# A change to a kernel

A Trainium2 kernel in raw Bass. Each change is traced through the code before it is run; then its result is given, and at the end why.

## The inputs

From the reference program:

~~~python
D_MODEL = 1024
BATCH = 1
SEQ = 512
DEPTH = 2
CHUNK = 64
MEM_LEN = 256
N_MIXERS = 2
N_A = (DEPTH + 1) // 2
N_B = DEPTH // 2
D_LRU = D_MODEL // 2
LRU_BLOCKS = 8
LRU_BLK = D_LRU // LRU_BLOCKS
CONV_WIDTH = 4
LRU_C = 8.0
FOX_HEADS = 8
FOX_HD = 64
FOX_WIDTH = FOX_HEADS * FOX_HD
Q_BLOCK = 128
XA_HEADS = 4
XA_HD = 128
XA_WIDTH = XA_HEADS * XA_HD
D_FF = 4 * D_MODEL
EPS = 1e-6
NEG_INF = -1e30
D_RWKV = D_MODEL // 2
HEAD_SIZE = 64
N_HEADS = D_RWKV // HEAD_SIZE
D_DECAY_LORA = max(32, int(round(1.8 * D_MODEL ** 0.5 / 32)) * 32)
D_AAA_LORA = max(32, int(round(1.8 * D_MODEL ** 0.5 / 32)) * 32)
D_MV_LORA = max(32, int(round(0.7 * D_MODEL ** 0.5 / 32)) * 32)
D_GATE_LORA = max(32, int(round(0.6 * D_MODEL ** 0.8 / 32)) * 32)
D_POOL = D_MODEL // 2
POOL_WINDOWS = (2, 4, 8, 16)
N_POOL_GROUPS = len(POOL_WINDOWS)
POOL_GROUP = D_POOL // N_POOL_GROUPS
D_FF_2 = ((8 * D_MODEL // 3 + 255) // 256) * 256
N_IN = N_SHIFT + D_POOL + 2 * D_MODEL
def setup_inputs(seed=0):
    out = dict(first_inputs(seed))
    for name, value in second_inputs(seed + 1).items():
        if name != "x":
            out[name + "_2"] = value
    return out
def setup_inputs(seed=0):
    import zlib
    import numpy as np
    out = dict(_drawn_inputs(seed))
    spreads = {}
    factors = {'norm_mem': 8.0,
     'xa_q_gain': 8.0,
     'xa_k_gain': 8.0,
     'b_rgate': 8.0,
     'b_igate': 8.0,
     'fox_q_gain': 8.0,
     'fox_k_gain': 8.0,
     'norm1_g_2': 3.423,
     'v_down_2': 5.148,
     'mu_v_2': 8.0,
     'w_up_2': 8.0,
     'a0_2': 8.0,
     'a_up_2': 3.713,
     'v0_2': 41.435,
     'v_up_2': 5.525,
     'k_k_2': 35.336,
     'k_a_2': 5.481,
     'r_k_2': 2.855,
     'lnx_g_2': 7.761,
     'lnx_b_2': 64.0,
     'pool_scale_2': 5.754,
     'norm2_g_2': 7.276}
    for name, (base, spread) in spreads.items():
        noise = np.random.default_rng([zlib.crc32(name.encode()), seed]).standard_normal(out[name].shape)
        drawn = base * np.exp(spread * noise) if base else spread * noise
        out[name] = __import__('jax').numpy.asarray(drawn.astype(out[name].dtype))
    for name, factor in factors.items():
        out[name] = (out[name] * factor).astype(out[name].dtype)
    return out
~~~

## The kernel

This version passes the check below. Parts that the changes do not touch are left out, as marked.

~~~python
from contextlib import ExitStack
import concourse.bass as bass
from concourse import mybir
F32 = mybir.dt.float32
F32R = mybir.dt.float32r
ALU = mybir.AluOpType
ACT = mybir.ActivationFunctionType
AX = mybir.AxisListType
P = 128
D = 1024
T = 512
KT = D // P
NT = T // P
MEM = 256
MT_ = MEM // P
D_FF = 4096
# ... lines 17 to 21 left out
SLAB = 256
BANKS = 8
NORMS = 9
# ... lines 25 to 29 left out
SHIFT_TILES = 15
ADA_COLS = 192
N_MOD = 6 * D
# ... lines 33 to 38 left out
FF_TILES = 8
CHUNKS1 = D_FF // (FF_TILES * P)
# ... lines 41 to 44 left out
def vector_rows():
    tiles = [
# ... lines 47 to 62 left out
class Plan:
    def __init__(self):
        self.job = {}
        self.slab = {}
# ... lines 67 to 69 left out
    def add(self, *key):
        assert key not in self.job, key
        self.job[key] = self.n
        self.n += 1
# ... lines 74 to 77 left out
        self.slab[name, layer, s] = len(self.last)
# ... lines 79 to 81 left out
    def lin(self, name, layer, slabs, blocks=2):
        for s in range(slabs):
            self.slab_jobs(name, layer, s, blocks)
    def block(self, name, l, s, b):
        if b == 0:
            self.slab[name, l, s] = len(self.last)
            self.last.append(0)
        self.add(name, l, s, b)
        self.last[self.slab[name, l, s]] = self.n - 1
# ... lines 91 to 97 left out
                self.add("fox_o", l, j - 3)
    def attend(self, name, layer, units):
# ... lines 100 to 109 stand in the diff
                for t in range(4):
                    self.add("qT", t)
    def walk(self):
# ... lines 113 to 116 left out
        for l in range(2):
# ... lines 118 to 159 left out
            for c in range(CHUNKS1):
                for s in range(4):
                    self.slab_jobs("up", (l, c), s, 2)
                    if (c, s) == (0, 0):
# ... lines 164 to 174 stand in the diff
            for name in ("lw", "la") + (("lv",) if l else ()):
                for t in range(4):
# ... lines 177 to 261 left out
            for c, n in enumerate(CHUNKS2):
                for i in range(n // 2):
# ... lines 264 to 266 left out
                    self.lin("fu", (l, c, i), 1)
# ... lines 268 to 275 stand in the diff
        self.eng, self.sem, self.n = eng, sem, 0
    def mark(self, ins):
        self.n += 1
        ins.then_inc(self.sem, 1)
    def step(self, ins):
        self.mark(ins)
        self.settle()
    def settle(self):
        self.eng.wait_ge(self.sem, self.n)
def program(nc, d, out):
    plan = Plan()
    J = plan.job
    VEC = vector_rows()
    ctx = ExitStack()
    with ctx:
        def sb(name, shape, dt=F32, at=None):
            return (at or ctx).enter_context(nc.sbuf_tensor(name, shape, dt))
        def sem(name):
            return ctx.enter_context(nc.semaphore(name))
        psum = ctx.enter_context(nc.psum_tensor("psum", [P, BANKS, 512], F32))
        xT = sb("xT", [P, KT, T])
        SPARE = KT * FOX_H
        slabs = [sb(name, [P, SPARE + 2 * KT * SLAB], dt) for name, dt in (("raw", F32), ("whi", F32R), ("wlo", F32R))]
        raw, whi, wlo = (x[:, SPARE:].rearrange("p (g k n) -> p g k n", g=2, k=KT) for x in slabs)
# ... lines 300 to 302 left out
        ident = sb("ident", [P, P])
        ident2 = sb("ident2", [P, HD])
        mean_all = sb("mean_all", [P, P])
# ... lines 306 to 308 left out
        ones = sb("ones", [P, 8])
# ... lines 310 to 319 left out
        epst = sb("epst", [P, 2])
        cact = sb("cact", [P, 8])
        mod = sb("mod", [P, 2, 48])
        gmod = sb("gmod", [P, 4, 8])
        omm = sb("omm", [P, 31])
# ... lines 325 to 328 left out
        PC = sb("PC", [P, 4, T // CH])
# ... lines 330 to 342 stand in the diff
        e.close()
# ... lines 344 to 353 left out
        sb("between", [P, 9 * T], F32, e)
# ... lines 355 to 368 left out
        B = 4 * T
# ... lines 370 to 378 left out
        n_sq = carve(rest, B, 3, T)
        n_acc = carve(rest, B + 3 * T, T)
        n_rs = carve(rest, B + 4 * T, T)
        n_rstd = carve(rest, B + 5 * T, T)
        n_val = carve(rest, B + 6 * T, 3, T)
# ... lines 384 to 386 left out
        ada_acc = carve(rest, B + 9 * T + 2 * KT * ADA_COLS, N_MOD)
# ... lines 388 to 417 left out
        GL = carve(rest, o, 2, T)
        ST = carve(rest, o + 2 * T, 3, 4, HD)
        o += 2 * T + 3 * 4 * HD
        LA = carve(rest, o, T)
# ... lines 422 to 446 left out
        o_val = carve(ho, 0, KT, T)
        o_tok = carve(mo, 0, NT, D)
        made = {}
        def S(name):
            if name not in made:
                made[name] = ctx.enter_context(nc.semaphore(name))
            return made[name]
# ... lines 454 to 462 left out
        hi_done = S("hi_done")
        raw_used = S("raw_used")
        written = S("written")
# ... lines 466 to 468 left out
        ada_done = S("ada_done")
        block = ctx.enter_context(nc.Block())
        def V(name, i=0, rows=P):
            c = VEC[name][0] + i
            return vec[0:rows, c:c + 1]
        def bank(job):
            return psum[:, job % BANKS, :]
        def ready(eng, job, more=0):
            eng.wait_ge(written, job + 1 + more)
        def evacuated(eng, job, more=0):
            eng.wait_ge(bank_read[job % BANKS], job // BANKS + 1 + more)
        def vals(ni):
            return KT * sum(n not in RAW_NORMS for n in range(ni))
# ... lines 482 to 495 left out
        def rows(name, src, r=0, cols=slice(0, P)):
# ... lines 497 to 719 left out
        def _(act):
            q = Seq(act, S("act_seq"))
            def hi(g, c=0, slabs=0, last=None, jobs=0):
                if g >= len(plan.last):
                    return
                act.wait_ge(landed[g % 2], 16 * (g // 2 + 1) + 8 * slabs * c)
                if g >= 2:
                    act.wait_ge(written, (plan.last[g - 2] if last is None else last) + 1 + jobs * c)
                if g == plan.slab["v", 1, 1]:
                    act.activation(whi_wide, raw_wide, ACT.Copy).then_inc(hi_done, 1)
                else:
                    act.activation(whi[:, g % 2, :, :], raw[:, g % 2, :, :], ACT.Copy).then_inc(hi_done, 1)
            def free(ins, job):
                ins.then_inc(bank_read[job % BANKS], 1)
# ... lines 734 to 749 left out
            def norm_squares(ni, tiles=range(KT)):
                for t in tiles:
                    x_ready(act, ni, t)
                    if t >= 3:
                        act.wait_ge(S("norm_added"), 7 * (ni - 1) + max(1, t - 3))
                    act.activation(n_sq[:, t % 3, :], xT[:, t, :], ACT.Square).then_inc(S("norm_sq"), 1)
            def norm_root(ni):
# ... lines 757 to 767 stand in the diff
                    act.activation(hh[:, t, :], xT[:, t, :], ACT.Copy, scale=gain(t)).then_inc(S("norm_hi"), 1)
            def squares(sq, tiles):
                for i, x in enumerate(tiles):
# ... lines 771 to 776 left out
            def attention(name, l, units, base, parts, cols, o, between=None, fill=None):
                for i in range(units + STORE):
                    if i < units:
                        act.wait_ge(S("att_max"), base + i + 1)
# ... lines 781 to 827 left out
            for l in range(2):
                def mem_high(m):
                    for t in range(KT):
                        act.activation(memh[m][:, t, :], memT[:, t, :], ACT.Copy,
                                       scale=V("norm_mem", 8 * m + t)).then_inc(S("mem_hi"), 1)
# ... lines 833 to 915 left out
                else:
                    def token_heads(name, s, x):
                        for b in range(NT + 1):
# ... lines 919 to 924 left out
                            if b:
                                n, c = NT * x + b - 1, 8 * (b - 1) + 4 * s
                                act.wait_ge(S("head_sum"), n + 1)
                                act.activation(hn[:, 0, c:c + 4], hn[:, 0, c:c + 4], ACT.Sqrt, scale=1.0 / HD,
                                               bias=tk[:, 2, b - 1:b]).then_inc(S("head_root"), 1)
# ... lines 930 to 986 left out
                    def fox():
                        for j in range(PAIRS + 4):
                            if j < PAIRS:
                                n = P * (j % NT + 1)
                                for i in range(2):
# ... lines 992 to 995 left out
                                    free(act.activation(f_p[:, u % 6, 0:n], bank(J["fox_s", l, j, i])[:, 0:n], ACT.Exp,
                                                        bias=stat[:, 0, u % 6:u % 6 + 1],
# ... lines 998 to 1006 left out
                            if j >= 4:
                                b, h, t = J["fox_o", l, j - 4], (j - 4) // NT, (j - 4) % NT
                                ready(act, b)
                                act.activation(mh[:, h, t * P:(t + 1) * P], bank(b)[:, 0:P], ACT.Copy).then_inc(S("fox_hi"), 1)
# ... lines 1011 to 1022 left out
                for s in range(5):
                    if s < 4:
                        hi(plan.slab["wo", l, s] + 1)
# ... lines 1026 to 1031 stand in the diff
                        if cc == 0:
                            hi(g0 + i + 1)
                            if i == 0:
# ... lines 1035 to 1043 stand in the diff
                            m, j = 2 * i + b, J["up", (l, cc), i, b]
                            evacuated(act, j, 2 * c)
                            act.activation(mh[:, m, :], f_t[:, m % 2, :], ACT.Square).then_inc(hid_hi, 1)
                mlp1(0, 0)
# ... lines 1048 to 1061 stand in the diff
                    act.activation(dst, bank(j)[0:rows, :], ACT.Copy, scale=omm[0:rows, c:c + 1])\
                       .then_inc(S("shift_own"), 1)
                c0 = SHIFT_TILES * l
                def own_tiles(i, name, s, dst):
# ... lines 1066 to 1080 stand in the diff
                own_tiles(1, "k2", 0, K2)
                hi(plan.slab["k2", l, 1] + 1)
# ... lines 1083 to 1097 left out
                act.activation(X1, C2, ACT.Exp, scale=-KAPPA).then_inc(S("decays"), 1)
                act.activation(SG, SG, ACT.Exp, scale=-KAPPA).then_inc(S("decays"), 1)
                act.wait_ge(S("decays"), 3 * l + 2)
                act.activation(C2, C2, ACT.Exp, scale=KAPPA).then_inc(S("decays"), 1)
# ... lines 1102 to 1248 left out
                for s in range(5):
# ... lines 1250 to 1253 left out
                    for t in (2 * s - 2, 2 * s - 1) if s else ():
                        x_ready(act, ni, t)
                        act.activation(mh[:, t, :], xT[:, t, :], ACT.Copy, scale=gmod[:, 2 * l + 1, t:t + 1])\
                           .then_inc(S("raw_hi"), 1)
# ... lines 1258 to 1269 left out
                norm_hi(ni, (l, 24), range(4, KT))
                for b in range(2):
                    act.wait_ge(S("gate_bias"), 2 * l + 1)
# ... lines 1273 to 1278 stand in the diff
                        hi(g + 1)
                        for b in range(2):
# ... lines 1281 to 1285 left out
                    for b in range(2):
# ... lines 1287 to 1290 left out
                        act.activation(mh[:, m, :], f_v[:, m % 2, :], ACT.Copy).then_inc(hid_hi, 1)
                for c, n in enumerate(CHUNKS2):
                    for i in range(n // 2):
                        gated(c, i)
# ... lines 1295 to 1307 stand in the diff
            def free(ins, job):
                ins.then_inc(bank_read[job % BANKS], 1)
            def f32(x):
                return x.bitcast(F32)
            def lo(g, more=0):
                if g >= len(plan.last):
                    return
                dve.wait_ge(hi_done, g + 1 + more)
                if g == plan.slab["v", 1, 1]:
                    ins = dve.tensor_tensor(wlo_wide, raw_wide, f32(whi_wide), ALU.subtract)
                else:
                    ins = dve.tensor_tensor(wlo[:, g % 2, :, :], raw[:, g % 2, :, :], f32(whi[:, g % 2, :, :]), ALU.subtract)
                ins.then_inc(raw_used, 1)
# ... lines 1321 to 1323 left out
            def norm_sums(ni, tiles=range(1, KT)):
                for t in tiles:
                    dve.wait_ge(S("norm_sq"), 8 * (ni - 1) + t + 1)
                    if t == 1:
                        dve.tensor_tensor(n_acc, n_sq[:, 0, :], n_sq[:, 1, :], ALU.add).then_inc(S("norm_added"), 1)
# ... lines 1329 to 1364 stand in the diff
                    dve.scalar_tensor_tensor(hl[:, t, :], xT[:, t, :], gain(t), f32(hh[:, t, :]), ALU.mult, ALU.subtract)\
                       .then_inc(S("norm_lo"), 1)
            def head_norm(rs, l, first, i, parts, n=T):
# ... lines 1368 to 1394 left out
            def adaln(l):
                j = J["mod", l]
                ready(dve, j)
                c = VEC["ada_b_2"][0] + 48 * l
                free(dve.tensor_tensor(mod[:, l, :], bank(j)[:, 0:48], vec[:, c:c + 48], ALU.add), j)
                evacuated(dve, j)
                for i, name in enumerate(("norm1_g_2", "norm2_g_2")):
# ... lines 1402 to 1413 stand in the diff
                        j = J[name + "_s", l, i]
# ... lines 1415 to 1434 left out
                    if u >= 0:
                        j = J[name + "_o", l, u]
                        dve.wait_ge(S("att_hi"), base + u + 1)
# ... lines 1438 to 1487 left out
            for l in range(2):
# ... lines 1489 to 1683 left out
                for s in range(4):
# ... lines 1685 to 1689 left out
                    if s:
                        raw_lo(ni, lambda t: V("norm_mlp", 8 * l + t), (2 * s - 2, 2 * s - 1))
                        norm_sums(ni, range(max(1, 2 * s - 2), 2 * s))
                raw_lo(ni, lambda t: V("norm_mlp", 8 * l + t), (6, 7))
# ... lines 1694 to 1699 stand in the diff
                        lo(g0 + i + 1, 8 * c)
                        dve.wait_ge(ada_landed[i % 2], 16 * (16 * l + 4 * cc + i // 2 + 1) + 64 * c)
                        first = (8 * cc + i) * ADA_COLS
                        acc = ada_acc[:, bass.ds(c * (8 * ADA_COLS) + first, ADA_COLS)] if cc == 1 else ada_acc[:, first:first + ADA_COLS]
                        for k in range(KT):
# ... lines 1705 to 1707 left out
                            else:
                                dve.wait_ge(ada_done, a0 + 8 * i + k + 64 * c)
                                ins = dve.scalar_tensor_tensor(acc, w, cact[:, k:k + 1], acc, ALU.mult, ALU.add)
                            ins.then_inc(ada_done, 1)
# ... lines 1712 to 1715 left out
                        for b in range(2):
                            if i < 4:
# ... lines 1718 to 1726 left out
                                dve.tensor_tensor(ml[:, m, :], f_v[:, m % 2, :], f32(mh[:, m, :]), ALU.subtract)\
                                   .then_inc(hid_done, 1)
                            else:
# ... lines 1730 to 1752 stand in the diff
                    dve.wait_ge(S("shift_own"), SHIFT_TILES * l + shifted[0])
                    free(dve.scalar_tensor_tensor(dst[:, 1:T], bank(j)[0:rows, 0:T - 1], mu, dst[:, 1:T], ALU.mult, ALU.add), j)
                m0 = SHIFT_TILES * l
                def before_tiles(i, name, s, dst):
                    lo(plan.slab[name, l, s] + 1)
# ... lines 1758 to 1768 stand in the diff
                for s in range(2):
                    before_tiles(1, "k2", s, K2)
                evacuated(dve, J["k2", l, 1, 1])
                for t in range(4):
                    dve.tensor_scalar(KK[:, t, :], K2[:, t, :], V("k_k_2", 4 * l + t), None, ALU.mult).then_inc(S("kk_raw"), 1)
# ... lines 1774 to 1777 left out
                dve.tensor_tensor(SG, C2, SG, ALU.subtract).then_inc(S("cum_decay"), 1)
# ... lines 1779 to 1783 left out
                dve.reciprocal(hn[:, 1, :], hn[:, 0, :]).then_inc(S("kk_inv"), 1)
# ... lines 1785 to 1838 left out
                def state_step(m, c):
                    cc = 2 * m + c
# ... lines 1841 to 2018 left out
                    dve.sem_inc(S("gate_bias"), 1)
# ... lines 2020 to 2028 left out
                def gated(c, i):
# ... lines 2030 to 2043 left out
                    if (c, i) == (0, 0):
                        bias_of(1)
                        dve.wait_ge(S("gate_bias"), 2 * l + 2)
# ... lines 2047 to 2051 left out
                    for b in range(2):
                        m, j = 2 * i + b, J["fu", (l, c, i), 0, b]
                        dve.wait_ge(hid_hi, n0 + m + 1)
                        dve.tensor_tensor(ml[:, m, :], f_v[:, m % 2, :], f32(mh[:, m, :]), ALU.subtract).then_inc(hid_done, 1)
                for c, n in enumerate(CHUNKS2):
                    for i in range(n // 2):
                        gated(c, i)
                    for i in range(4):
                        lo(plan.slab["fd", (l, c), i] + 1)
                        for b in range(2):
                            j, t = J["fd", (l, c), i, b], 2 * i + b
# ... lines 2063 to 2075 stand in the diff
            def start(*key, c=0, jobs=0):
                j = J[key]
                assert j == todo[0], (key, j, todo)
                todo[0] += 1
                if j >= BANKS:
                    pe.wait_ge(bank_read[j % BANKS], j // BANKS + (jobs // BANKS) * c)
                return bank(j)
            def done(ins):
                ins.then_inc(written, 1)
# ... lines 2085 to 2088 left out
            def ahead(*key):
                j = J[key]
# ... lines 2091 to 2097 stand in the diff
                def tile(p, b, k):
                    w = (slice(0, P), g % 2, k, slice(b * P, (b + 1) * P))
                    last = k == (first - 1) % K
# ... lines 2101 to 2106 stand in the diff
                        before(k)
                        for b in range(blocks):
                            if beside and k:
                                beside(k - 1, b)
                            tile(banks[b], b, k)
                    return
                for b in range(blocks) if only is None else [only]:
                    p = start(name, layer, s, b, c=c, jobs=jobs)
                    for k in [*range(first, K), *range(first)]:
                        if beside:
                            beside(b, k)
                        tile(p, b, k)
            def linear_tokens(name, layer, s, operand, tiles, n=SLAB, before=None, beside=None, only=None):
# ... lines 2120 to 2130 left out
                if before:
                    banks = [start(name, layer, s, b) for b in range(tiles)]
# ... lines 2133 to 2143 left out
            def mean_square(ni):
                pe.wait_ge(S("norm_added"), 7 * ni)
                p = start("ms", ni)
                done(pe.matmul(p, mean_all[:, :], n_acc, start=True, stop=True))
            def normed(ni):
                return lambda k: pe.wait_ge(S("norm_lo"), 8 * ni + k + 1)
            def head_means(l, first, m, sq, n=T):
                for i in range(4):
# ... lines 2152 to 2163 stand in the diff
                return pe.matmul(p[:, XA_H * b + k:XA_H * b + k + 1], src[:, k, b * P:(b + 1) * P], mean_128[:, 0:1],
                                 start=True, stop=True)
            def attention(name, l, units, base, scores, turn, values, between=None, fill=None):
# ... lines 2167 to 2178 stand in the diff
                        done(values(u, start(name + "_o", l, u)))
                    if between and i == 2:
                        between()
# ... lines 2182 to 2196 left out
            for l in range(2):
# ... lines 2198 to 2383 left out
                def mlp1(cc, c):
                    n0 = 32 * l + 8 * cc
                    for s in range(4):
# ... lines 2387 to 2394 stand in the diff
                    mlp1(1, c)
# ... lines 2396 to 2409 stand in the diff
                for t in range(4):
                    p = start("lw", l, t)
                    done(pe.matmul(p, WA[0:HD, t * P:(t + 1) * P], LA[0:HD, :], start=True, stop=True))
# ... lines 2413 to 2447 left out
                def products(name, m, left, right):
                    ms = slice(m * P, (m + 1) * P)
# ... lines 2450 to 2700 left out
                for b in range(4):
# ... lines 2702 to 2708 left out
                    linear("pa", (l, b), 0, y, K=4, before=lambda k: pe.wait_ge(S("ya_lo"), 4 * l + k + 1))
                    linear("pb", (l, b), 0, (mh[:, 4:8, :], ml[:, 4:8, :]), K=4,
                           before=lambda k: evacuated(pe, J["pool", l, k]))
                for s in range(4):
                    linear("wo2", l, s, h, before=(lambda k: pe.wait_ge(S("mixed_lo"), 8 * l + k + 1)) if s == 0 else None)
# ... lines 2714 to 2731 stand in the diff
                    g, bias = plan.slab[name, (l, 0, 0), 0], bank(j)
                    def bias_tile(k, b):
                        w = (slice(0, P), g % 2, k, slice(b * P, (b + 1) * P))
# ... lines 2735 to 2746 left out
                for c, n in enumerate(CHUNKS2):
                    for i in range(n // 2):
                        if (c, i) != (0, 0):
                            linear("fg", (l, c, i), 0, h, before=normed(ni) if (c, i) == (0, 1) else None)
                            linear("fu", (l, c, i), 0, h)
# ... lines 2752 to 2760 stand in the diff
                done(ins)
# ... lines 2762 to 2782 left out
~~~

## The check

Each version is built for the chip and then run in the instruction-level simulator with its race detector on. The run must end, and the outputs must be finite and agree with the reference within bounds. A version can fail by a data race, a semaphore race, a deadlock, NaN or inf, wrong values, a read of memory that it has not written, or a refusal by the build. The simulator fills memory that was never written with NaN and refuses most reads of bytes that still belong to an earlier tile.

## Change 1, to the kernel above

~~~diff
--- before.py
+++ after.py
@@ -100,10 +100,10 @@
         for i in range(units + VALUES):
             if i < units:
                 self.add(name + "_s", layer, i)
-                if layer == 0:
-                    self.block(("memk", "memv")[i // 4], 1, i // 2 % 2, i % 2)
             if TURN <= i < units + TURN:
                 self.add(name + "_t", layer, i - TURN)
+            if layer == 0 and i < units:
+                self.block(("memk", "memv")[i // 4], 1, i // 2 % 2, i % 2)
             if i >= VALUES:
                 self.add(name + "_o", layer, i - VALUES)
             if layer and i == 2:
@@ -164,11 +164,13 @@
                         self.add("ms", 2 * l + 1)
                 self.lin("down", (l, c), 4)
         for l in range(2):
-            self.add("ms", 4 + 2 * l)
             if l == 0:
                 self.add("mod", 1)
+            self.add("ms", 4 + 2 * l)
+            self.add("rb", 4 + 2 * l)
             self.lin("lat", l, 1)
             self.lin("gl1", l, 1, 1)
+            self.add("lb", l)
             if l:
                 self.lin("vl", l, 1, 1)
             self.slab_jobs("k2", l, 0, 2)
@@ -268,8 +270,10 @@
                     if (c, i) == (0, 0):
                         self.add("fb", l, 1)
                 self.lin("fd", (l, c), 4)
+        for i in range(0, 8, 2):
+            self.add("outT", i)
         self.add("ms", 8)
-        for i in range(8):
+        for i in range(1, 8, 2):
             self.add("outT", i)
 class Seq:
     def __init__(self, eng, sem):
@@ -330,13 +334,15 @@
         shc = sb("shc", [P, 2, KT, 3], F32R)
         rtok = sb("rtok", [P, 2, NT])
         fbias = sb("fbias", [P, 2, 2])
+        lbias = sb("lbias", [P, 4])
+        shc1 = sb("shc1", [P, 2, KT, 3], F32R)
         hn = sb("hn", [P, 2, 32])
         tk = sb("tk", [P, 3, NT])
         bfb = sb("bfb", [P, FOX_H])
         xr = sb("xr", [P, 2, NT * XA_H])
         gqk = sb("gqk", [P, 2])
         lf = sb("lf", [P, 2, NT * FOX_H], F32R)
-        sb("padding", [P, 112])
+        sb("padding", [P, 60])
         e = ExitStack()
         hh = sb("hh", [P, KT, T], F32R, e)
         hl = sb("hl", [P, KT, T], F32R, e)
@@ -757,11 +763,16 @@
                 j = J["ms", ni]
                 ready(act, j)
                 free(act.activation(n_rs, bank(j), ACT.Sqrt, bias=epst[:, 0:1]), j)
-            def norm_hi(ni, shift=None, tiles=range(KT)):
+            def norm_hi(ni, shift=None, tiles=range(KT), front=None):
                 for t in tiles:
                     act.wait_ge(S("norm_val"), vals(ni) + t + 1)
+                    if front is not None and t < KT - 1:
+                        act.wait_ge(S("raw_read"), 7 * front + t + 1)
+                    elif front is not None:
+                        ready(act, J["gl1", front, 0, 0])
                     b = mod[:, shift[0], shift[1] + t:shift[1] + t + 1] if shift else 0.0
-                    act.activation(hh[:, t, :], n_val[:, t % 3, :], ACT.Identity, bias=b).then_inc(S("norm_hi"), 1)
+                    act.activation(hh[:, t, :], n_val[:, t % 3, :], ACT.Identity, bias=b)\
+                       .then_inc(S("norm_hi" if front is None else "front_hi"), 1)
             def raw_hi(ni, gain, tiles):
                 for t in tiles:
                     x_ready(act, ni, t)
@@ -1026,6 +1037,8 @@
                     if s:
                         raw_hi(ni, lambda t: V("norm_mlp", 8 * l + t), (2 * s - 2, 2 * s - 1))
                         norm_squares(ni, (2 * s - 2, 2 * s - 1))
+                def next_vector(t):
+                    return gmod[:, 0, t:t + 1] if l else V("norm_mix", 8 + t)
                 def mlp1(cc, c):
                     g0 = plan.slab["up", (l, cc), 0]
                     for i in range(8):
@@ -1035,9 +1048,9 @@
                                 norm_root(ni)
                         elif cc == CHUNKS1 - 1:
                             hi(g0 + i + 1)
-                            if l == 0 and i >= 5:
-                                raw_hi(2, lambda t: V("norm_mix", 8 + t), (2 * i - 10, 2 * i - 9))
-                                norm_squares(2, (2 * i - 10, 2 * i - 9))
+                            if i >= 5:
+                                raw_hi(2 * l + 2, next_vector, (2 * i - 10, 2 * i - 9))
+                                norm_squares(2 * l + 2, (2 * i - 10, 2 * i - 9))
                         else:
                             hi(g0 + i + 1, c, 8, J["up", (l, cc), 0, 0] + 2 * i - 1, 16)
                         for b in range(2) if i < 4 else ():
@@ -1048,14 +1061,26 @@
                 for c in loop(act, CHUNKS1 - 2):
                     mlp1(1, c)
                 mlp1(CHUNKS1 - 1, 0)
-                if l == 0:
-                    raw_hi(2, lambda t: V("norm_mix", 8 + t), (6, 7))
-                    norm_squares(2, (6, 7))
+                raw_hi(2 * l + 2, next_vector, (6, 7))
+                norm_squares(2 * l + 2, (6, 7))
             for l in range(2):
-                if l == 0:
-                    norm_squares(4)
-                norm_root(4 + 2 * l)
-                norm_hi(4 + 2 * l, (l, 0))
+                ni = 4 + 2 * l
+                act.activation(rtok[:, 1, :], rtok[:, 1, :], ACT.Sqrt)
+                hi(plan.slab["gl1", l, 0])
+                j = J["ms", ni]
+                ready(act, j)
+                free(act.activation(rtok[:, 0, :], bank(j)[:, 0:NT], ACT.Sqrt, bias=epst[:, 0:1]), j)
+                j = J["rb", ni]
+                ready(act, j)
+                free(act.activation(n_rstd, bank(j), ACT.Copy), j)
+                hi(plan.slab["gl1", l, 0] + 1)
+                norm_hi(ni, (l, 0), front=l)
+                def own_latent(x, c, dst, rows=P):
+                    act.wait_ge(S("latent_scaled"), 3 * l + x + 1)
+                    act.activation(n_sq[0:rows, x, :], n_sq[0:rows, x, :], ACT.Identity, bias=lbias[0:rows, x:x + 1])\
+                       .then_inc(S("latent_shifted"), 1)
+                    act.wait_ge(S("latent_shifted"), 3 * l + x + 1)
+                    act.activation(dst, n_sq[0:rows, x, :], ACT.Copy, scale=omm[0:rows, c:c + 1]).then_inc(S("shift_own"), 1)
                 def own_part(name, s, b, c, dst, rows=P):
                     j = J[name, l, s, b]
                     ready(act, j)
@@ -1066,15 +1091,14 @@
                     hi(plan.slab[name, l, s] + 1)
                     for b in range(2):
                         own_part(name, s, b, c0 + 4 * i + 2 * s + b, dst[:, 2 * s + b, :])
-                hi(plan.slab["lat", l, 0] + 1)
-                own_part("lat", 0, 0, c0 + 12, LA)
-                own_part("lat", 0, 1, c0 + 13, GL[:, 0, :])
-                hi(plan.slab["gl1", l, 0] + 1)
-                own_part("gl1", 0, 0, c0 + 14, GL[0:32, 1, :], 32)
+                evacuated(act, J["lb", l])
+                own_latent(0, c0 + 12, LA)
+                own_latent(1, c0 + 13, GL[:, 0, :])
+                own_latent(2, c0 + 14, GL[0:32, 1, :], 32)
                 if l:
                     hi(plan.slab["vl", l, 0] + 1)
                     own_part("vl", 0, 0, 2 * SHIFT_TILES, VL[0:32, :], 32)
-                evacuated(act, J["gl1", l, 0, 0])
+                act.wait_ge(S("latent_mixed"), 3 * l + 3)
                 act.activation(LA[0:HD, :], LA[0:HD, :], ACT.Tanh).then_inc(S("decay_latent"), 1)
                 act.activation(GL[:, 0, :], GL[:, 0, :], ACT.Sigmoid).then_inc(S("gate_latent"), 1)
                 act.activation(GL[0:32, 1, :], GL[0:32, 1, :], ACT.Sigmoid).then_inc(S("gate_latent"), 1)
@@ -1273,6 +1297,9 @@
                     act.activation(f_t[:, b, :], f_t[:, b, :], ACT.Silu, bias=fbias[:, 0, b:b + 1])\
                        .then_inc(S("first_gate"), 1)
                 ready(act, J["fb", l, 1])
+                def final_values(tiles):
+                    for t in tiles:
+                        act.activation(o_val[:, t, :], xT[:, t, :], ACT.Copy, scale=V("final_g_2", t)).then_inc(S("final_val"), 1)
                 def gated(c, i):
                     g, n0 = plan.slab["fg", (l, c, i), 0], 64 + 22 * l + 8 * c
                     if (c, i) != (0, 0):
@@ -1295,13 +1322,24 @@
                     for i in range(4):
                         hi(plan.slab["fd", (l, c), i] + 1)
                         if c == 2 and i:
+                            if l == 0:
+                                raw_hi(6, lambda t: gmod[:, 2, t:t + 1], (2 * i - 2, 2 * i - 1))
                             norm_squares(6 + 2 * l, (2 * i - 2, 2 * i - 1))
+                            if l:
+                                final_values((2 * i - 2, 2 * i - 1))
+                if l == 0:
+                    raw_hi(6, lambda t: gmod[:, 2, t:t + 1], (6, 7))
                 norm_squares(6 + 2 * l, (6, 7))
-            norm_root(8)
+                if l:
+                    final_values((6, 7))
+            j = J["ms", 8]
+            ready(act, j)
+            free(act.activation(tk[:, 0, :], bank(j)[:, 0:NT], ACT.Sqrt, bias=epst[:, 0:1]), j)
+            act.wait_ge(S("final_factor"), 1)
             for i in range(0, 8, 2):
                 j = J["outT", i]
                 ready(act, j)
-                free(act.activation(o_tok[:, i // 2, 0:T], bank(j), ACT.Copy), j)
+                free(act.activation(o_tok[:, i // 2, 0:T], bank(j), ACT.Copy, scale=tk[:, 1, i // 2:i // 2 + 1]), j)
         @block.vector
         def _(dve):
             q = Seq(dve, S("dve_seq"))
@@ -1329,36 +1367,26 @@
                     else:
                         dve.wait_ge(S("norm_added"), 7 * (ni - 1) + t - 1)
                         dve.tensor_tensor(n_acc, n_acc, n_sq[:, t % 3, :], ALU.add).then_inc(S("norm_added"), 1)
-            def norm(ni, gain, shift=None, slab=None):
-                evacuated(dve, J["ms", ni])
-                q.mark(dve.reciprocal(n_rstd, n_rs))
-                if slab is not None:
-                    lo(slab)
-                q.settle()
-                norm_apply(ni, gain, shift)
-            def norm_apply(ni, gain, shift=None, between=None):
+            def norm_apply(ni, gain, shift=None, between=None, front=None):
+                his, los, base = (S("norm_hi"), S("norm_lo"), 8 * ni) if front is None else (S("front_hi"), S("front_lo"), 8 * front)
                 for t in range(KT + 1):
                     if between:
                         between(t)
                     if t < KT:
-                        if 3 <= t and ni < 8:
-                            dve.wait_ge(S("norm_lo"), 8 * ni + t - 2)
-                        if ni < 8:
-                            dst = n_val[:, t % 3, :]
-                        else:
-                            dst = o_val[:, t, :]
-                        dve.scalar_tensor_tensor(dst, xT[:, t, :], gain(t), n_rstd, ALU.mult, ALU.mult)\
+                        if 3 <= t:
+                            dve.wait_ge(los, base + t - 2)
+                        dve.scalar_tensor_tensor(n_val[:, t % 3, :], xT[:, t, :], gain(t), n_rstd, ALU.mult, ALU.mult)\
                            .then_inc(S("norm_val"), 1)
-                    if t >= 1 and ni < 8:
+                    if t >= 1:
                         s = t - 1
-                        dve.wait_ge(S("norm_hi"), 8 * ni + s + 1)
+                        dve.wait_ge(his, base + s + 1)
                         if shift:
                             b = mod[:, shift[0], shift[1] + s:shift[1] + s + 1]
                             dve.scalar_tensor_tensor(hl[:, s, :], n_val[:, s % 3, :], b, f32(hh[:, s, :]),
-                                                     ALU.add, ALU.subtract).then_inc(S("norm_lo"), 1)
+                                                     ALU.add, ALU.subtract).then_inc(los, 1)
                         else:
                             dve.tensor_tensor(hl[:, s, :], n_val[:, s % 3, :], f32(hh[:, s, :]), ALU.subtract)\
-                               .then_inc(S("norm_lo"), 1)
+                               .then_inc(los, 1)
             def raw_lo(ni, gain, tiles):
                 for t in tiles:
                     dve.wait_ge(S("norm_hi"), 8 * ni + t + 1)
@@ -1402,12 +1430,15 @@
                     c = VEC[name][0] + 8 * l
                     q.mark(dve.scalar_tensor_tensor(gmod[:, 2 * l + i, :], mod[:, l, 8 + 24 * i:16 + 24 * i], 1.0,
                                                     vec[:, c:c + 8], ALU.add, ALU.mult))
-                q.mark(dve.tensor_copy(shc[:, l, :, 0], mod[:, l, 24:32]))
-                q.mark(dve.memset(rtok[:, :, :], 1.0))
+                if l == 0:
+                    q.mark(dve.memset(rtok[:, :, :], 1.0))
+                for sh, c in ((shc, 24), (shc1, 0)):
+                    x = mod[:, l, c:c + 8]
+                    q.step(dve.tensor_copy(sh[:, l, :, 0], x))
+                    q.mark(dve.tensor_tensor(sh[:, l, :, 1], x, f32(sh[:, l, :, 0]), ALU.subtract))
+                    q.mark(dve.tensor_tensor(sh[:, l, :, 2], x, x, ALU.subtract))
                 q.settle()
-                q.mark(dve.tensor_tensor(shc[:, l, :, 1], mod[:, l, 24:32], f32(shc[:, l, :, 0]), ALU.subtract))
-                q.mark(dve.tensor_tensor(shc[:, l, :, 2], mod[:, l, 24:32], mod[:, l, 24:32], ALU.subtract))
-                q.settle()
+                dve.sem_inc(S("modulation"), 1)
             def attention(name, l, units, base, width, factor, o, between=None, fill=None):
                 for i in range(units + STORE):
                     if i < units:
@@ -1694,6 +1725,8 @@
                 norm_sums(ni, (6, 7))
                 if l == 0:
                     dve.wait_ge(S("c_act"), 1)
+                def next_vector(t):
+                    return gmod[:, 0, t:t + 1] if l else V("norm_mix", 8 + t)
                 def mlp1(cc, c):
                     g0, n0, a0 = plan.slab["up", (l, cc), 0], 32 * l + 8 * cc, 256 * l + 64 * cc + 16
                     for i in range(8):
@@ -1730,23 +1763,47 @@
                                 j, t = J["down", (l, cc), i - 4, b], 2 * (i - 4) + b
                                 ready(dve, j, 16 * c)
                                 add_x(j, t)
-                        if l == 0 and cc == CHUNKS1 - 1 and i >= 5:
-                            raw_lo(2, lambda t: V("norm_mix", 8 + t), (2 * i - 10, 2 * i - 9))
-                            norm_sums(2, range(max(1, 2 * i - 10), 2 * i - 8))
+                        if cc == CHUNKS1 - 1 and i >= 5:
+                            raw_lo(2 * l + 2, next_vector, (2 * i - 10, 2 * i - 9))
+                            norm_sums(2 * l + 2, range(max(1, 2 * i - 10), 2 * i - 8))
                 mlp1(0, 0)
                 for c in loop(dve, CHUNKS1 - 2):
                     mlp1(1, c)
                 mlp1(CHUNKS1 - 1, 0)
-                if l == 0:
-                    raw_lo(2, lambda t: V("norm_mix", 8 + t), (6, 7))
-                    norm_sums(2, (6, 7))
+                raw_lo(2 * l + 2, next_vector, (6, 7))
+                norm_sums(2 * l + 2, (6, 7))
             for l in range(2):
-                if l == 0:
-                    norm_sums(4)
-                norm(4 + 2 * l, lambda t: gmod[:, 2 * l, t:t + 1], (l, 0))
+                ni = 4 + 2 * l
+                lo(plan.slab["gl1", l, 0])
+                evacuated(dve, J["ms", ni])
+                dve.reciprocal(rtok[:, 1, :], rtok[:, 0, :]).then_inc(S("norm_factor"), 1)
                 if l == 0:
                     adaln(1)
+                evacuated(dve, J["rb", ni])
+                def latent(x, name, b, rows=P):
+                    j = J[name, l, 0, b]
+                    ready(dve, j)
+                    free(dve.tensor_tensor(n_sq[0:rows, x, :], n_rstd[0:rows, :], bank(j)[0:rows, :], ALU.mult), j)
+                    evacuated(dve, j)
+                    dve.sem_inc(S("latent_scaled"), 1)
+                latent(0, "lat", 0)
+                latent(1, "lat", 1)
+                def front_between(t):
+                    if t == 1:
+                        lo(plan.slab["gl1", l, 0] + 1)
+                    if t == 5:
+                        latent(2, "gl1", 0, 32)
+                        j = J["lb", l]
+                        ready(dve, j)
+                        q.step(dve.tensor_copy(lbias[:, 0:3], bank(j)[:, 0:6:2]))
+                        free(dve.tensor_tensor(lbias[:, 0:3], lbias[:, 0:3], bank(j)[:, 1:6:2], ALU.add), j)
+                norm_apply(ni, lambda t: gmod[:, 2 * l, t:t + 1], (l, 0), front_between, l)
                 shifted = [0]
+                def before_latent(x, mu, dst, rows=P):
+                    shifted[0] += 1
+                    dve.wait_ge(S("shift_own"), SHIFT_TILES * l + shifted[0])
+                    dve.scalar_tensor_tensor(dst[:, 1:T], n_sq[0:rows, x, 0:T - 1], mu, dst[:, 1:T], ALU.mult, ALU.add)\
+                       .then_inc(S("latent_mixed"), 1)
                 def before_part(name, s, b, mu, dst, rows=P):
                     j = J[name, l, s, b]
                     shifted[0] += 1
@@ -1758,11 +1815,9 @@
                     for b in range(2):
                         t = 4 * i + 2 * s + b
                         before_part(name, s, b, V("mu_shift_2", m0 + t), dst[:, 2 * s + b, :])
-                lo(plan.slab["lat", l, 0] + 1)
-                before_part("lat", 0, 0, V("mu_shift_2", m0 + 12), LA)
-                before_part("lat", 0, 1, V("mu_shift_2", m0 + 13), GL[:, 0, :])
-                lo(plan.slab["gl1", l, 0] + 1)
-                before_part("gl1", 0, 0, V("mu_shift_2", m0 + 14, 32), GL[0:32, 1, :], 32)
+                before_latent(0, V("mu_shift_2", m0 + 12), LA)
+                before_latent(1, V("mu_shift_2", m0 + 13), GL[:, 0, :])
+                before_latent(2, V("mu_shift_2", m0 + 14, 32), GL[0:32, 1, :], 32)
                 if l:
                     lo(plan.slab["vl", l, 0] + 1)
                     before_part("vl", 0, 0, V("mu_v_2", 0, 32), VL[0:32, :], 32)
@@ -2063,13 +2118,19 @@
                             ready(dve, j)
                             add_x(j, t, mod[:, l, 40 + t:41 + t])
                         if c == 2 and i:
+                            if l == 0:
+                                raw_lo(6, lambda t: gmod[:, 2, t:t + 1], (2 * i - 2, 2 * i - 1))
                             norm_sums(6 + 2 * l, range(max(1, 2 * i - 2), 2 * i))
+                if l == 0:
+                    raw_lo(6, lambda t: gmod[:, 2, t:t + 1], (6, 7))
                 norm_sums(6 + 2 * l, (6, 7))
-            norm(8, lambda t: V("final_g_2", t))
+            evacuated(dve, J["ms", 8])
+            dve.reciprocal(tk[:, 1, :], tk[:, 0, :]).then_inc(S("final_factor"), 1)
+            dve.wait_ge(S("final_factor"), 1)
             for i in range(1, 8, 2):
                 j = J["outT", i]
                 ready(dve, j)
-                free(dve.tensor_copy(o_tok[:, i // 2, T:D], bank(j)), j)
+                free(dve.tensor_scalar(o_tok[:, i // 2, T:D], bank(j), tk[:, 1, i // 2:i // 2 + 1], None, ALU.mult), j)
         @block.tensor
         def _(pe):
             todo = [0]
@@ -2091,7 +2152,7 @@
                 pe.wait_ge(bank_read[j % BANKS], j // BANKS)
                 return bank(j)
             def linear(name, layer, s, operand, K=KT, blocks=2, n=T, before=None, c=0, slabs=0, jobs=0, only=None,
-                       first=0, beside=None):
+                       first=0, beside=None, read=None):
                 g = plan.slab[name, layer, s]
                 pe.wait_ge(raw_used, g + 1 + slabs * c)
                 xh, xl = operand
@@ -2101,6 +2162,8 @@
                     ins = three(p[:, 0:n], whi[w], wlo[w], xh[:, k, 0:n], xl[:, k, 0:n], k == first, last)
                     if last:
                         done(ins)
+                    elif read is not None:
+                        ins.then_inc(read, 1)
                 if before:
                     banks = [start(name, layer, s, b, c=c, jobs=jobs) for b in range(blocks)]
                     for k in [*range(first, K), *range(first)]:
@@ -2152,12 +2215,6 @@
                     pe.wait_ge(S("head_sq"), (8 if l else 0) + first + i + 1)
                     p = start("hn", l, first + i)
                     done(pe.matmul(p[:, 0:n], m[:, :], sq[:, i, 0:n], start=True, stop=True))
-            def adaln(l):
-                p = start("mod", l)
-                pe.wait_ge(ada_done, 256 * (l + 1) + 16)
-                for n in range(48):
-                    ins = pe.matmul(p[:, n:n + 1], ada_acc[:, n * P:(n + 1) * P], ones[:, 0:1], start=True, stop=True)
-                done(ins)
             def query_sums(l, p, src, b, k):
                 if (b, k) == (0, 0):
                     pe.wait_ge(S("head_sq"), 8 + 8 * l)
@@ -2167,12 +2224,12 @@
                 for i in range(units + VALUES):
                     if i < units:
                         done(scores(i, start(name + "_s", l, i)))
-                        if fill:
-                            fill(i)
                     u = i - TURN
                     if 0 <= u < units:
                         pe.wait_ge(S("att_probs"), base + u + 1)
                         done(turn(u, start(name + "_t", l, u)))
+                    if fill and i < units:
+                        fill(i)
                     u = i - VALUES
                     if u >= 0:
                         evacuated(pe, J[name + "_t", l, u])
@@ -2387,8 +2444,16 @@
                         linear("up", (l, cc), s, h, before=normed(2 * l + 1) if (cc, s) == (0, 0) else None, c=c, slabs=8, jobs=16)
                         if (cc, s) == (0, 0):
                             mean_square(2 * l + 1)
+                    def next_mods(s):
+                        def mods_beside(b, k):
+                            n = 16 * s - 16 + 8 * b + k
+                            if n == 0:
+                                ahead("mod", 1)
+                            pe.wait_ge(ada_done, 256 + 16 + 8 * -(-(n + 1) * P // ADA_COLS))
+                            pe.matmul(bank(J["mod", 1])[:, n:n + 1], ada_acc[:, n * P:(n + 1) * P], ones[:, 0:1], start=True, stop=True)
+                        return mods_beside if l and cc == CHUNKS1 - 1 and s else None
                     for s in range(4):
-                        linear("down", (l, cc), s, y, c=c, slabs=8, jobs=16,
+                        linear("down", (l, cc), s, y, c=c, slabs=8, jobs=16, beside=next_mods(s),
                                before=(lambda k: pe.wait_ge(hid_done, n0 + k + 3 + 8 * c)) if s == 0 else None)
                 mlp1(0, 0)
                 for c in loop(pe, CHUNKS1 - 2):
@@ -2396,14 +2461,47 @@
                 todo[0] += 16 * (CHUNKS1 - 3)
                 mlp1(CHUNKS1 - 1, 0)
             for l in range(2):
-                mean_square(4 + 2 * l)
                 if l == 0:
-                    adaln(1)
-                linear("lat", l, 0, h, before=normed(4 + 2 * l))
-                linear("gl1", l, 0, h, blocks=1)
+                    p = start("mod", 1)
+                    done(pe.matmul(p[:, 47:48], ada_acc[:, 47 * P:48 * P], ones[:, 0:1], start=True, stop=True))
+                def factor_beside(ni, count, banks, k):
+                    if k == 5:
+                        pe.wait_ge(S("norm_added"), 7 * ni)
+                        for b in range(NT):
+                            ins = pe.matmul(banks[0][:, b:b + 1], n_acc[:, b * P:(b + 1) * P], mean_all[:, 0:1], start=True, stop=True)
+                        done(ins)
+                    if k == 7:
+                        pe.wait_ge(S("norm_factor"), count)
+                        for b in range(NT):
+                            ins = pe.matmul(banks[1][:, b * P:(b + 1) * P], rtok[:, 1, b:b + 1].to_broadcast([P, P]), ident[:, :],
+                                            start=True, stop=True)
+                        done(ins)
+                ni = 4 + 2 * l
+                front_banks = start("ms", ni), start("rb", ni)
+                lat_bias = bank(J["lb", l])
+                def raw_front(k):
+                    factor_beside(ni, 2 * l + 1, front_banks, k)
+                    pe.wait_ge(S("norm_lo"), 8 * ni + k + 1)
+                def latent_bias(name, x, b, k):
+                    g = plan.slab[name, l, 0]
+                    w = (slice(0, P), g % 2, k, slice(b * P, (b + 1) * P))
+                    if (x, k) == (0, 0):
+                        ahead("lb", l)
+                        pe.wait_ge(S("modulation"), l + 1)
+                    pe.matmul(lat_bias[:, 2 * x:2 * x + 2], whi[w], shc1[:, l, k, 0:2], start=((x, k) == (0, 0)), stop=False)
+                    return pe.matmul(lat_bias[:, 2 * x:2 * x + 2], wlo[w], shc1[:, l, k, 0:3:2], start=False, stop=((x, k) == (2, KT - 1)))
+                linear("lat", l, 0, h, before=raw_front, beside=lambda k, b: latent_bias("lat", b, b, k))
+                for b in range(2):
+                    latent_bias("lat", b, b, KT - 1)
+                latent_marks = lambda b, k: latent_bias("gl1", 2, 0, k)
+                linear("gl1", l, 0, h, blocks=1, beside=latent_marks, read=S("raw_read"))
+                start("lb", l)
+                done(latent_bias("gl1", 2, 0, KT - 1))
+                def front_ready(k):
+                    pe.wait_ge(S("front_lo"), 8 * l + k + 1)
                 if l:
-                    linear("vl", l, 0, h, blocks=1)
-                linear("k2", l, 0, h)
+                    linear("vl", l, 0, h, blocks=1, before=front_ready)
+                linear("k2", l, 0, h, before=None if l else front_ready)
                 small = 80 * l + (32 if l == 0 else 48)
                 pe.wait_ge(s_lora, small)
                 pe.wait_ge(S("decay_latent"), l + 1)
@@ -2714,18 +2812,7 @@
                 ni = 5 + 2 * l
                 norm_banks = start("ms", ni), start("rb", ni)
                 def raw_tile(k):
-                    if k == 5:
-                        pe.wait_ge(S("norm_added"), 7 * ni)
-                        for b in range(NT):
-                            ins = pe.matmul(norm_banks[0][:, b:b + 1], n_acc[:, b * P:(b + 1) * P], mean_all[:, 0:1],
-                                            start=True, stop=True)
-                        done(ins)
-                    if k == 7:
-                        pe.wait_ge(S("norm_factor"), l + 1)
-                        for b in range(NT):
-                            ins = pe.matmul(norm_banks[1][:, b * P:(b + 1) * P], rtok[:, 1, b:b + 1].to_broadcast([P, P]), ident[:, :],
-                                            start=True, stop=True)
-                        done(ins)
+                    factor_beside(ni, 2 * l + 2, norm_banks, k)
                     pe.wait_ge(S("raw_lo"), 8 * l + k + 1)
                 def biased(x, before):
                     name, j = ("fg", "fu")[x], J["fb", l, x]
@@ -2752,9 +2839,14 @@
                     for s in range(4):
                         linear("fd", (l, c), s, y, K=n,
                                before=(lambda k: pe.wait_ge(hid_done, n0 + 8 * c + k + 3)) if s == 0 else None)
-            mean_square(8)
-            pe.wait_ge(S("norm_val"), vals(NORMS))
-            for i in range(8):
+            for i in [*range(0, 8, 2), *range(1, 8, 2)]:
+                if i == 1:
+                    pe.wait_ge(S("norm_added"), 7 * 8)
+                    p = start("ms", 8)
+                    for b in range(NT):
+                        ins = pe.matmul(p[:, b:b + 1], n_acc[:, b * P:(b + 1) * P], mean_all[:, 0:1], start=True, stop=True)
+                    done(ins)
+                pe.wait_ge(S("final_val"), 4 + 4 * (i % 2))
                 p = start("outT", i)
                 for t in range(4):
                     ins = pe.transpose(p[:, t * P:(t + 1) * P], o_val[:, 4 * (i % 2) + t, (i // 2) * P:(i // 2 + 1) * P], ident[:, :])
~~~

### Trace

1. Hunks in order.
 - Plan: memk/memv fill blocks move after the turn job. Second half becomes mod (l=0), ms, rb, lat, gl1, lb. Even outT jobs precede ms 8.
 - SBUF: `lbias` and `shc1` are added, padding goes from 112 to 60.
 - ACT: `norm_hi` gains `front` (front_hi, raw_read). `raw_hi` of norms 4 and 6 now runs in the preceding mlp, and the squares of norm 4 move there. The front computes Sqrt on `rtok`, copies rb to `n_rstd`, and runs `own_latent` on `n_sq`. `final_values` writes `o_val`.
 - DVE: `norm` goes, `norm_apply` takes `front`, and adaln fills both `shc` and `shc1`. Also new are raw_lo for 4 and 6, `latent`, `before_latent`, and a scaled final evacuation.
 - PE: `read=` marks, mod 1 beside the last down slabs, `factor_beside`, `latent_bias` in bank lb, reordered outT.

2. Space. `lbias` is 16 B, `shc1` is 2*8*3*4 = 192 B, together 208 B. Padding shrinks by 52*4 = 208 B. The net change of the sizes alone is zero.

3. Plan order against PE. Per l: `front_banks = start("ms"), start("rb")`, lat 0 and 1, gl1, then `start("lb", l)`, and for l=0 `start("mod", 1)` first. All agree with the plan. Attention: the PE fill moved behind the turn as the plan did. At the end the order is outT 0,2,4,6, ms, outT 1,3,5,7, matching the plan.

4. Mod columns beside down. CHUNKS1 = 4. For l=1, cc=3, s=1..3, n = 16s-16+8b+k runs 0..47. Is the bank free? mod is 8 jobs after down (s0,b0), so it is the same bank, and `ahead("mod", 1)` should wait for that evacuation. Down s1..s3 use six other banks. The n=47 wait is 272 + 8*32 = 528, reached by DVE at cc=3, i=7. DVE does that before `ready` of down s3, and its `lo(g0+8)` needs only down s2 written. No cycle there. Column 47 is written again with `done`, which is harmless because every column has start=True and nothing accumulates.

5. Raw norm 4. raw_hi on ACT reads `gmod[:, 0, t]`; adaln ends with `q.settle()` and DVE goes on to increments that ACT awaits in the mlp. It overwrites hh from i=5, after ACT has met the up jobs at i<4. Counts are 8 on norm_hi and 8 on norm_lo, as before; the later rewriting uses front_hi and front_lo, so bases 8*ni still hold. norm_val still gets 8 for norms 4 and 6. Norm 8 gives none now, and its PE wait is removed.

6. Rewriting h during gl1. ACT writes hh[t] after `S("raw_read") >= 7*front+t+1`; `tile` increments that after the gl1 matmuls at k=t for k=0..6, and t=7 waits gl1's `written`. Lat read the same tile earlier on the in-order PE. DVE's hl[s] follows front_hi s+1. That path is ordered. Does it deadlock? gl1 needs lo(gl1), done first on DVE. `lo(gl1+1)` at t=1 needs ACT's hi(gl1+1), which needs only lat written. latent(2) at t=5 needs gl1, which does not wait on front_lo. It moves.

7. Latent values. lat holds W^T(x*gain); `latent` multiplies by `n_rstd`, and the bias is col0+col1 of W^T applied to the hi, lo and zero parts of mod[:, l, 0:8]. `norm_hi(ni, (l, 0))` adds the same shift. In bank lb only (x,k)=(0,0) has start=True; PSUM rules make later first writes to columns 2..5 overwrite on cleared bits. The arithmetic holds. Each n_sq slot goes from DVE to ACT through latent_scaled, is settled by latent_shifted, and returns by shift_own. ACT's later use of n_sq follows `latent_mixed >= 3l+3`. Whether LA or GL share bytes with n_sq depends on left-out offsets.

8. Slab reuse under the new weight readers. Let L be the lat slab; gl1 is L+1 and the next slab (k2 0 or vl) is L+2, in the same half L%2. `tile` calls `done(ins)` at k=7 for b=0 and b=1, so `written` reaches J[lat,1]+1 with the last main lat matmul. Only afterwards does PE issue:
 `for b in range(2): latent_bias("lat", b, b, KT - 1)`
 Each call reads `whi[:, L%2, 7, ...]` and `wlo[:, L%2, 7, ...]`, four matmuls with no increment of their own.
 ACT runs `hi(plan.slab["gl1", l, 0] + 1)`, i.e. hi(L+2). Its waits are landed[L%2] and `written >= plan.last[L] + 1`. `lin("lat", l, 1)` makes last[L] the job (lat,1), apart from left-out lines of slab_jobs that the diff does not alter. ACT then writes all of `whi[:, L%2, :, :]`.

9. Does anything else order that ACT write after those four reads? Before it on ACT stand `ready(act, J["rb", ni])` and the rb evacuation; rb is done at k=7 before the lat tiles at k=7. landed follows a DMA into raw, which concerns raw rather than PE's whi. The first signal that covers the bias matmuls is gl1's raw_read or `written` (matmuls finish in program order), and ACT waits for that only inside `norm_hi`, after the hi. DVE's `lo(gl1+1)` at t=1 comes after front_hi... checked: `between(1)` runs before the t=1 wait on front_hi 1, after latent(1), which waits only for (lat,1) written, so wlo half L%2 is exposed as well. The queue order on PE orders the matmuls among themselves only. This stays open on both l=0 and l=1.

10. The gl1 counterpart: `latent_bias("gl1", 2, 0, 7)` comes after gl1's done, but it carries lb's `done`. ACT reaches hi(L+3) only after `evacuated(act, J["lb", l])`, so that one is closed. Likewise the feed-forward bias has `ready(act, J["fb", l, 1])` before the gated slabs. The lat tail has no such line.

11. Final part. `final_values` writes o_val after the last fg/fu jobs were read, and PE waits final_val 4 or 8. Norm 8's factor: ACT Sqrt to tk[:,0], DVE reciprocal after the bank's release, `final_factor` awaited by both. outT 7 reuses outT 0's bank, whose release needs only ms 8, issued earlier. PSUM scaling with a [P,1] SBUF scalar is a legal operand. `factor_beside` counts 2l+1 and 2l+2 match one reciprocal at each place.

12. Weighing: waits, counts, job order and arithmetic agree. The one exposed access is the pair of k=7 lat bias reads of whi and wlo, issued after the `written` increment that frees the slab; ACT and DVE may overwrite it with slab L+2. The forecast is a data race on the weight slab in the second half's first layer. The remaining doubt is whether a left-out line raises last for lat, or the timing hides it.

Verdict before the run: it fails with a data race (chance of passing: 22 in 100).

### Result

The version failed with a data race.

~~~text
RaceCondition: Single-core race (core 0)
WRITE(whi) without proper synchronization with prior op READ(whi) which is PE instruction #5589, but this WRITE is only synchronized with PE instructions through #5588.
Prior Instruction I-14748 :  PE Matmult out=[dt.float32@psum_set+3072:[[4096, 128], [1, 2]]] in=[dt.float32r@shc1_set+21:[[48, 128], [1, 2]], dt.float32r@whi_set+1856:[[4160, 128], [1, 128]]] start_tensor_calc=False stop_tensor_calc=False tile_size=(128, 128) tile_position=(0, 0) 
Current Instruction I-2381 : ACT Activation wait:S[written]>=381 out=[dt.float32r@whi_set+64:[[4160, 128], [1, 2048]]] in=[dt.float32@raw_set+64:[[4160, 128], [1, 2048]], 0, 1, 0] func=ActivationFunctionType.Copy  update:S[hi_done]++1
~~~

## Why change 1 failed

Another version passed the same check. Against the failing version:

~~~diff
--- before.py
+++ after.py
@@ -169,8 +169,8 @@
             self.add("ms", 4 + 2 * l)
             self.add("rb", 4 + 2 * l)
             self.lin("lat", l, 1)
+            self.add("lb", l)
             self.lin("gl1", l, 1, 1)
-            self.add("lb", l)
             if l:
                 self.lin("vl", l, 1, 1)
             self.slab_jobs("k2", l, 0, 2)
@@ -2481,6 +2481,8 @@
                 lat_bias = bank(J["lb", l])
                 def raw_front(k):
                     factor_beside(ni, 2 * l + 1, front_banks, k)
+                    for b in range(2):
+                        latent_bias("lat", b, b, k)
                     pe.wait_ge(S("norm_lo"), 8 * ni + k + 1)
                 def latent_bias(name, x, b, k):
                     g = plan.slab[name, l, 0]
@@ -2490,13 +2492,13 @@
                         pe.wait_ge(S("modulation"), l + 1)
                     pe.matmul(lat_bias[:, 2 * x:2 * x + 2], whi[w], shc1[:, l, k, 0:2], start=((x, k) == (0, 0)), stop=False)
                     return pe.matmul(lat_bias[:, 2 * x:2 * x + 2], wlo[w], shc1[:, l, k, 0:3:2], start=False, stop=((x, k) == (2, KT - 1)))
-                linear("lat", l, 0, h, before=raw_front, beside=lambda k, b: latent_bias("lat", b, b, k))
-                for b in range(2):
-                    latent_bias("lat", b, b, KT - 1)
-                latent_marks = lambda b, k: latent_bias("gl1", 2, 0, k)
-                linear("gl1", l, 0, h, blocks=1, beside=latent_marks, read=S("raw_read"))
+                linear("lat", l, 0, h, before=raw_front)
                 start("lb", l)
-                done(latent_bias("gl1", 2, 0, KT - 1))
+                def gate_bias(b, k):
+                    ins = latent_bias("gl1", 2, 0, k)
+                    if k == KT - 1:
+                        done(ins)
+                linear("gl1", l, 0, h, blocks=1, beside=gate_bias, read=S("raw_read"))
                 def front_ready(k):
                     pe.wait_ge(S("front_lo"), 8 * l + k + 1)
                 if l:
~~~

The message's operands decode exactly. `whi_set+1856` is 64 + 7*256: half 0, k=7, b=0. `shc1_set+21` is l=0, k=7. `psum_set+3072` is bank 6, column 0. The read is thus the first matmul of `latent_bias("lat", b, b, KT - 1)`, issued after `linear("lat", ...)` had attached `done(ins)` to its last tile.

The writer is ACT's `hi(plan.slab["gl1", l, 0] + 1)`, which refills the same half and waits on `written>=381`. That covers PE only through #5588; the read is #5589. The rule, from the message, is that an engine's write needs a wait, direct or through other engines, covering every earlier read of the same bytes by another engine. PE queue order puts no wait on ACT.

The repair calls `latent_bias("lat", b, b, k)` inside `raw_front`, ahead of the tiles of the same k. All the lat bias reads then precede the final `done`, and since matmuls complete in program order (skill page), the wait covers them. This is a cure.

On a chip the order is equally missing. At the skill page's 0.833 ns per element, ACT reaches k=7 only after 1792 elements, about 1.5 us, so the four small matmuls likely finish first. Harm is unclear and not run.

The trace in hindsight. The forecast was right; steps 8 and 9 decided it. False: step 7, "The arithmetic holds", and step 12, "arithmetic agree". gl1 takes the path without `before`, so `beside(b, k)` already runs k=0..7, and `done(latent_bias("gl1", 2, 0, KT - 1))` then adds k=7 again with start=False: nine calls for eight k, doubling that term in columns 4 and 5. On a chip this would be a wrong gate bias. The trace missed it, and the passing version's `gate_bias` calls each k once.
The message settles the doubt over `last` for lat: its wait stops at #5588. The wlo half of step 9 is likely but unnamed. Step 7's LA/GL overlap with n_sq rested on left-out offsets.

To carry over. When extra reads of a weight slab are attached to a linear, check that each is covered by an increment that the refill of the slab waits for, and count the helper's calls per k on each path, with and without `before`, including any tail call.
